# A change to a kernel

A Trainium2 kernel in raw Bass. Each change is traced through the code before it is run; then its result is given, and at the end why.

## The inputs

From the reference program:

~~~python
D_MODEL = 1024
BATCH = 1
SEQ = 256
DEPTH = 2
GRID_W = 64
CTX_LEN = 256
N_MOD = 9
D_FF = 2816
RMS_EPS = 1e-6
NEG_INF = -1e30
ROPE_THETA = 10000.0
N_MIX_GROUPS = 4
GROUP_W = D_MODEL // N_MIX_GROUPS
MIX_W = N_MIX_GROUPS * GROUP_W
MLA_HEADS = 4
MLA_NOPE = 64
MLA_ROPE = 32
MLA_V = GROUP_W // MLA_HEADS
MLA_Q_LORA = 256
MLA_KV_LORA = 128
MLA_QBLK = 128
NAT_HEADS = 4
NAT_HD = GROUP_W // NAT_HEADS
NAT_KR = 8
NAT_KC = 16
GDN_HEADS = 4
GDN_DK = 64
GDN_DV = GROUP_W // GDN_HEADS
GDN_CHUNK = 64
SSM_HEADS = 4
SSM_P = GROUP_W // SSM_HEADS
SSM_GROUPS = 2
SSM_STATE = 128
SSM_CHUNK = 128
CONV_K = 5
MLA_COLS = MLA_Q_LORA + MLA_KV_LORA + MLA_ROPE
NAT_COLS = 3 * GROUP_W
GDN_QK = GDN_HEADS * GDN_DK
GDN_QKV = 2 * GDN_QK + GDN_HEADS * GDN_DV
GDN_COLS = GDN_QKV + GROUP_W + 4 * GDN_HEADS
SSM_XBC = GROUP_W + 2 * SSM_GROUPS * SSM_STATE
SSM_COLS = GROUP_W + SSM_XBC + 2 * SSM_HEADS
IN_COLS = MLA_COLS + NAT_COLS + GDN_COLS + SSM_COLS
~~~

The reference program's inputs, by name, type and shape:

~~~text
x: float32 [1, 256, 1024]
c: float32 [1, 1024]
ctx: float32 [1, 256, 1024]
c_ctx: float32 [1024]
w_mod: float32 [2, 1024, 9216]
b_mod: float32 [2, 9216]
norm_g: float32 [2, 6, 1024]
ffn1_w1: float32 [2, 1024, 2816]
ffn1_w3: float32 [2, 1024, 2816]
ffn1_w2: float32 [2, 2816, 1024]
ffn2_w1: float32 [2, 1024, 2816]
ffn2_w3: float32 [2, 1024, 2816]
ffn2_w2: float32 [2, 2816, 1024]
w_in: float32 [2, 1024, 3256]
w_out: float32 [2, 1024, 1024]
mla_gq: float32 [2, 256]
mla_gkv: float32 [2, 128]
mla_wuq: float32 [2, 256, 384]
mla_wukv: float32 [2, 128, 512]
mla_gout: float32 [2, 256]
nat_rpb: float32 [2, 4, 15, 31]
nat_gout: float32 [2, 256]
gdn_conv_w: float32 [2, 5, 768]
gdn_a_log: float32 [2, 2, 4]
gdn_dt_bias: float32 [2, 2, 4]
gdn_gnorm: float32 [2, 64]
ssm_conv_w: float32 [2, 5, 768]
ssm_conv_b: float32 [2, 768]
ssm_a_log: float32 [2, 2, 4]
ssm_dt_bias: float32 [2, 2, 4]
ssm_d: float32 [2, 4]
ssm_gnorm: float32 [2, 256]
~~~

## The kernel

This version passes the check below. Parts that the changes do not touch are left out, as marked.

~~~python
from contextlib import ExitStack
import numpy as np
import concourse.bass as bass
from concourse import mybir
F32 = mybir.dt.float32
F32R = mybir.dt.float32r
ALU = mybir.AluOpType
ACT = mybir.ActivationFunctionType
AX = mybir.AxisListType.X
P = 128
RING = 4
SLOT = 8 * 272
EPS = 1e-6
NEG = -1e30
LEVELS = (5, 6)
C_IDENT, C_ONES, C_TRI, C_NEG, C_HALF, C_NATM = 0, 128, 256, 512, 768, 896
C_COS, C_SIN, C_ROT, C_PAIR, C_LEV = 960, 1216, 1472, 1504, 1536
C_FLIP = C_LEV + 2 * len(LEVELS) * P
C_DIR = C_FLIP + P
C_SEL = C_DIR + 2
C_TILE = C_SEL + 2
C_SPREAD = C_TILE + 4
C_END = C_SPREAD + 2 * P
def constants(grid_w, window, theta, rope, lat):
# ... lines 25 to 40 left out
    first = np.clip(q - window // 2, 0, grid_w - window)
# ... lines 42 to 66 left out
def trunk(nc, out, consts, x, c, ctx, c_ctx, w_mod, b_mod, norm_g, ffn1_w1, ffn1_w3, ffn1_w2,
# ... lines 68 to 70 left out
    LAYERS, D, _ = w_in.shape
    KC = D // P
    FF = ffn1_w1.shape[2]
    FB = FF // P
    LAT, CTX = x.shape[1], ctx.shape[1]
    T = LAT + CTX
    HALF = CTX
# ... lines 78 to 80 left out
    ROWS, RW = 4, 64
    NT = T // P
    MLA_SCALE, NAT_SCALE, GDN_SCALE = 96 ** -0.5, 64 ** -0.5, 64 ** -0.5
    PARTS = 2
    HB = FB // PARTS
    MOD_PIECES = NMOD * D // 256
    IN_PIECES = [[(1184, 256)], [(1440, 256)], [(1696, 256)], [(1952, 272)], [(2224, 256), (3248, 8)],
                 [(2480, 256)], [(2736, 256)], [(2992, 256)], [(0, 256)], [(256, 160)], [(416, 256)],
                 [(672, 256)], [(928, 256)]]
# ... lines 90 to 96 stand in the diff
    MOD_AFTER = {("up0", 0, 0): ("ffn0", 0), ("up1", 0, 0): ("ffn1", 0)}
    GAP_BEFORE = {("in", 0): ("gap0", 0), ("up0", 0, 1): ("gap1", 0), ("up0", 1, 0): ("gap2", 0),
                  ("in", 1): ("gap0", 1)}
    for l in range(LAYERS):
        stages += [((name, l, 0), count, True) for name, count in FFN_PIECES]
# ... lines 102 to 104 left out
    PIECES, SPLIT, SPLIT_PIECE = {}, [], []
# ... lines 106 to 110 left out
    for name, count, is_split in stages:
        for j in range(count):
# ... lines 113 to 115 left out
            if name in GAP_BEFORE and j == 0:
                for _ in range(MOD_PLAN[GAP_BEFORE[name]]):
                    next_piece(GAP_BEFORE[name], False)
# ... lines 119 to 125 stand in the diff
        if place is None or not 1 <= j <= MOD_PLAN[place]:
            return None
        return MOD_FIRST[place] + j - 1
    es = ExitStack()
    with es:
        ARENA = 30336
# ... lines 132 to 135 left out
        uT = sb("uT", [P, KC, T])
        cst_at = -(-nc.sbuf_base // 32) * 32
        cst = sb("cst", [P, C_END])
        ident_r = nc.alloc_sbuf_tensor_at("ident_r", [P, P], F32R, offset=cst_at + 4 * C_HALF)
        negmask_r = nc.alloc_sbuf_tensor_at("negmask_r", [P, 2, P], F32R, offset=cst_at + 4 * C_NEG)
        xT = sb("xT", [P, KC, T])
        ring = sb("ring", [P, RING, SLOT])
        prm = sb("prm", [P, LAYERS, 196])
        gpar = sb("gpar", [P, LAYERS, 36])
# ... lines 145 to 147 left out
        scT = sb("scT", [P, 2 * KC + 32])
# ... lines 149 to 155 left out
        ps = [es.enter_context(nc.psum_tensor(f"bank{b}", [P, 512], F32)) for b in range(8)]
        sems = {}
        def sem(name):
            if name not in sems:
                sems[name] = es.enter_context(nc.semaphore(name))
            return sems[name]
        ident = cst[:, C_IDENT:C_IDENT + P]
# ... lines 163 to 166 left out
        def view(at, *shape, parts=slice(0, P)):
            n = int(np.prod(shape))
            v = arena[parts, at:at + n]
            if len(shape) == 1:
                return v
            names = "abcd"[:len(shape)]
            return v.rearrange(f"p ({' '.join(names)}) -> p {' '.join(names)}",
                               **{k: s for k, s in zip(names, shape)})
        def rounded(name, at, *shape):
            return nc.alloc_sbuf_tensor_at(name, [P, *shape], F32R, offset=arena_at + 4 * at)
        uh, ul = rounded("uh", 0, KC, T), rounded("ul", 4096, KC, T)
        wh, wl = rounded("wh", 8192, 2, 2048), rounded("wl", 12288, 2, 2048)
        hh, hl = rounded("hh", 16384, HB, T), rounded("hl", 22016, HB, T)
        uTh, ul_in = rounded("uTh", ARENA, KC, T), rounded("ul_in", 15488, KC, T)
        wh_in, wl_in = rounded("wh_in", 19584, 2, SLOT), rounded("wl_in", 23936, 2, SLOT)
        sq = view(16384, KC, T)
        silu_t = view(27648, 2, T)
        sq_in, u_in = view(8192, KC, T), view(0, KC, T)
# ... lines 185 to 198 left out
        CIN = 4
# ... lines 200 to 233 left out
        tmp_s = view(27744, 2, 256)
        sc_s = uT[:, 4:6, :]
        xdt = uT[:, 6, :].rearrange("p (d n) -> p d n", d=2)
# ... lines 237 to 247 stand in the diff
        met = sem("met")
        def meeting(eng):
            count = [0]
            def meet():
                count[0] += 1
                eng.drain().then_inc(met, 1)
                eng.wait_ge(met, 4 * count[0])
            return meet
        def linked(eng, s):
            count = [0]
            def link(ins):
                count[0] += 1
                ins.then_inc(s, 1)
                eng.wait_ge(s, count[0])
# ... lines 262 to 269 left out
        row_copied, row_turned, mod_copied = sem("row_copied"), sem("row_turned"), sem("mod_copied")
        head_in = sem("head_in")
        cond_turned, cond_ready = sem("cond_turned"), sem("cond_ready")
        params_in, mla_w_in, nat_bias_in = sem("params_in"), sem("mla_w_in"), sem("nat_bias_in")
        setup_t, setup_copied = sem("setup_t"), sem("setup_copied")
        mod_ready = sem("mod_ready")
        x_ready, x_squared, x_scaled = sem("x_ready"), sem("x_squared"), sem("x_scaled")
        u_dve, u_act = sem("u_dve"), sem("u_act")
        sums_ready, rms_ready = sem("sums_ready"), sem("rms_ready")
# ... lines 279 to 283 left out
        UNITS = []
# ... lines 285 to 323 left out
        POST_BANK, PRE_BANK = 5, 4
# ... lines 325 to 330 left out
        def pre_halves(l, j):
            return halves(l, j == 2)
# ... lines 333 to 338 left out
        def wait_x(eng, q, m):
            if m in POOL_ADDS:
                eng.wait_ge(x_added, len(POOL_ADDS) * q + POOL_ADDS.index(m) + 1)
            else:
                eng.wait_ge(x_ready, (KC - len(POOL_ADDS)) * q + m + 1 - sum(a < m for a in POOL_ADDS))
# ... lines 344 to 355 left out
        def squares_of(j):
            return sq_in if j == 1 else sq
# ... lines 358 to 378 left out
        def _(sp):
            def piece(n, srcs):
                if n >= RING:
                    before = SPLIT[n - RING]
                    if before is None:
                        sp.wait_ge(mods_done, MOD_PIECE.index(n - RING) + 1)
                    else:
                        sp.wait_ge(wl_ready, before + 1)
                for dst, src in srcs:
                    sp.dma_start(dst, src).then_inc(weights_landed[n % RING], 16)
            def cols(n, k, w):
                return ring[:, n % RING, 0:k * w].rearrange("p (k w) -> p k w", k=k)
            def mod_piece(g):
                l, p = divmod(g, MOD_PIECES)
                n = MOD_PIECE[g]
                src = rows(w_mod[l])[:, :, p * 256:(p + 1) * 256]
                piece(n, [(cols(n, KC, 256)[:, h:h + 4, :], src[:, h:h + 4, :]) for h in (0, 4)])
            def mod_pieces(place, first=0, last=None):
                if place not in MOD_PLAN:
                    return
                for g in range(MOD_FIRST[place] + first, MOD_FIRST[place] + (last or MOD_PLAN[place])):
                    mod_piece(g)
            def up_srcs(w1, w3, part):
                def srcs(p, n):
                    dst = ring[:, n % RING, 0:2048].rearrange("p (w k n) -> p w k n", w=2, k=KC)
# ... lines 404 to 406 left out
            def down_srcs(w2, part):
                def srcs(p, n):
                    dst = cols(n, HB, P)
# ... lines 410 to 412 left out
            def ffn(l, f, w1, w3, w2):
                for part in range(PARTS):
                    up, down = up_srcs(rows(w1[l]), rows(w3[l]), part), down_srcs(rows(w2[l]), part)
                    for j, n in enumerate(PIECES[f"up{part}", l, f]):
                        piece(n, up(j, n))
                        if j == 0:
# ... lines 419 to 461 stand in the diff
                for j, ranges in enumerate(IN_PIECES):
                    n = PIECES["in", l][j]
                    dst = cols(n, KC, IN_WIDTH[j])
# ... lines 465 to 475 left out
                sp.dma_start(mlaw[:, 768:1280], mla_wukv[l]).then_inc(mla_w_in, 16)
                mod_pieces(("mix", l), last=RING)
                sp.wait_ge(pieces_done, SPLIT[PIECES["in", l][-1]] + 1)
                with nc.allow_non_contiguous_dma(reason="Toeplitz expansion of the window bias"):
                    for t in range(2):
                        for rq in range(2):
                            for h in range(NH):
                                at = ((l * NH + h) * 15 + 7 - (2 * t + rq)) * 31 + 15 - (RW - 1)
                                src = bass.AP(nat_rpb.tensor, at, [(1, RW), (31, ROWS), (1, RW)])
                                dst = natb[rq * RW:(rq + 1) * RW, t, h, :].rearrange("p (r k) -> p r k", r=ROWS)
                                sp.dma_start(dst, src).then_inc(nat_bias_in, 16)
                mod_pieces(("mix", l), first=RING)
                for j in range(OUT_PIECES):
                    n = PIECES["out", l][j]
                    dst = cols(n, KC, 256)
                    piece(n, [(dst[:, h:h + 4, :], wo[:, h:h + 4, j * 256:(j + 1) * 256]) for h in (0, 4)])
                ffn(l, 1, ffn2_w1, ffn2_w3, ffn2_w2)
            sp.wait_ge(sem("out_copied"), 4)
            sp.dma_start(out.rearrange("b (t p) n -> p (b t) n", p=P), view(0, 2, D)).then_inc(sem("stored"), 16)
            sp.wait_ge(sem("stored"), 16)
        @block.tensor
        def _(pe):
# ... lines 498 to 518 stand in the diff
                    turned = pe.matmul(bank[:, 256 + 2 * b:258 + 2 * b], mod_row[:, b * P:(b + 1) * P],
                                       cst[:, C_SEL:C_SEL + 2], start=True, stop=True)
# ... lines 521 to 532 stand in the diff
                def bank(g):
                    return ps[banks[(g - first) % len(banks)]]
                for g in range(first, last):
                    mod_product(g, bank(g), g if g == first else max(g - len(banks) + 1, first))
                    if g > first and len(banks) == 2:
                        mod_turn(g - 1, bank(g - 1))
                    if g == last - 1 or len(banks) == 1:
                        mod_turn(g, bank(g))
            def spread(n, bank, hs):
                pe.wait_ge(inverse_ready, n + 1)
                at = quadrants(hs)
                for i in tiles_of(hs):
                    last = pe.matmul(bank[:, i * P:(i + 1) * P],
                                     cst[at, C_TILE + i:C_TILE + i + 1].to_broadcast([P - at.start, P]),
                                     inverse[at, :], start=True, stop=True)
                last.then_inc(inverse_spread, 1)
            def token_sums(bank, squares, hs, first, last):
                for i in tiles_of(hs):
# ... lines 551 to 556 stand in the diff
                    pe.wait_ge(x_squared, 8 * (3 * l + j) + m + 1)
                    done = token_sums(ps[PRE_BANK], squares_of(j)[:, m, :], hs, m == 0, m == KC - 1)
                    if m == 2 and second[0] is not None:
                        mod_product(*second, second[0])
                    if m == 5 and second[0] is not None:
                        mod_turn(*second)
                done.then_inc(sums_ready, 1)
                if third[0] is not None:
                    mod_product(*third, third[0] - 1)
                spread(6 * l + 2 * j, ps[PRE_BANK], hs)
                if third[0] is not None:
                    mod_turn(*third)
            def postnorm(l, j, first):
# ... lines 570 to 576 left out
                token_sums(ps[POST_BANK], ysq_of(j), hs, False, True).then_inc(sums_ready, 1)
# ... lines 578 to 580 left out
            def gap(l, j):
                first, second, third = gap_mods(l, j)
# ... lines 583 to 590 left out
            def ffn(l, f, hs):
# ... lines 592 to 594 left out
                for part in range(PARTS):
                    g0 = FB * i + HB * part
                    for j, n in enumerate(PIECES[f"up{part}", l, f]):
                        b = SPLIT[n] % 2
                        pe.wait_ge(wl_ready, SPLIT[n] + 1)
# ... lines 600 to 603 left out
                        for g, k in order:
                            if fresh and g == 0:
                                wait_low(pe, l, 2 * f, k)
                            ws = slice((g * KC + k) * P, (g * KC + k + 1) * P)
                            last = split_product(ps[2 * (j % 2) + g][:, t0:T], (wh[:, b, ws], wl[:, b, ws]),
# ... lines 609 to 614 stand in the diff
                            mod_product(ffn_mod(l, f, part, j), ps[6], ffn_mod(l, f, part, j))
                    for j, n in enumerate(PIECES[f"down{part}", l, f]):
                        b = SPLIT[n] % 2
                        pe.wait_ge(wl_ready, SPLIT[n] + 1)
# ... lines 619 to 626 left out
            def proj(l):
                def product(n, k):
                    kind, j, c0, w, dest = UNITS[n]
# ... lines 630 to 641 left out
                pe.wait_ge(wl_ready, SPLIT[PIECES["in", l][0]] + 1)
# ... lines 643 to 649 left out
                for n in range(2, NU):
                    j = UNITS[n][1]
                    if j != UNITS[n - 1][1]:
                        pe.wait_ge(wl_ready, SPLIT[PIECES["in", l][j]] + 1)
# ... lines 654 to 926 left out
            def scan(l):
                for n in range(NT):
# ... lines 929 to 984 left out
                    pe.wait_ge(mod_copied, mods[1])
# ... lines 986 to 1024 left out
            def store():
                for m in range(KC):
                    wait_x(pe, 3 * LAYERS - 1, m)
                for t in range(2):
                    for i in range(2):
                        for m in range(4):
                            last = pe.transpose(ps[2 * t + i][:, m * P:(m + 1) * P],
                                                xT[:, 4 * i + m, CTX + t * P:CTX + (t + 1) * P], ident)
# ... lines 1033 to 1045 stand in the diff
                proj(l)
                meet()
                chunks(l)
# ... lines 1049 to 1058 left out
            store()
        @block.scalar
        def _(act):
# ... lines 1062 to 1080 stand in the diff
                    act.wait_ge(row_turned, g)
                A(mod_row[:, :], bank[:, 256:512], ACT.Copy).then_inc(row_copied, 1)
            def mod_column_out(g, bank):
                l, p = divmod(g, MOD_PIECES)
                act.wait_ge(row_turned, g + 1)
                A(modT[:, l, 2 * p:2 * p + 2, :], bank[:, 256:260].rearrange("p (b v) -> p b v", b=2),
                  ACT.Copy).then_inc(mod_copied, 1)
            def mod_work(first, last, banks=(6,)):
                def bank(g):
                    return ps[banks[(g - first) % len(banks)]]
                for g in range(first, last):
                    if g > first and len(banks) == 2:
                        mod_column_out(g - 1, bank(g - 1))
                    mod_row_out(g, bank(g))
                    if g == last - 1 or len(banks) == 1:
                        mod_column_out(g, bank(g))
            def round_piece(n, floats, high=wh):
                act.wait_ge(weights_landed[n % RING], 32 * (n // RING + 1))
                if SPLIT[n] >= 2:
                    act.wait_ge(pieces_done, SPLIT[n] - 1)
                A(high[:, SPLIT[n] % 2, 0:floats], ring[:, n % RING, 0:floats], ACT.Copy).then_inc(wh_ready, 1)
            def norm(n, bank, hs):
                act.wait_ge(sums_ready, n + 1)
                at = quadrants(hs)
                A(root[at, :], bank[at, 0:P], ACT.Sqrt, bias=epsc[at, 0:1], scale=1.0 / D).then_inc(rms_ready, 1)
# ... lines 1106 to 1114 left out
            def load_sqrt():
                A(small[:, 60:61], epsc[:, 0:1], ACT.Sqrt)
            def round_next(l, j):
# ... lines 1118 to 1120 left out
                if j2 == 1:
                    act.wait_ge(pieces_done, SPLIT[PIECES["down1", l, 0][-1]] + 1)
                    round_piece(PIECES["in", l2][0], KC * IN_WIDTH[0], wh_in)
                else:
                    round_piece(PIECES["up0", l2, j2 // 2][0], 2048)
            def prenorm(l, j, second=(None, None), third=(None, None)):
# ... lines 1127 to 1136 stand in the diff
                    if m == KC - 1 and second[0] is not None:
                        mod_column_out(*second)
# ... lines 1139 to 1144 stand in the diff
                        act.wait_ge(x_scaled, 8 * p + m + 1)
                        A(u[:, m, 0:CTX], u[:, m, 0:CTX], ACT.Identity, scale=gpre[:, j, m, 0:1],
                          bias=modT[:, l, 3 * j * KC + m, 0:1]).then_inc(u_act, 1)
                    act.wait_ge(u_dve, 8 * p + m + 1)
                    if 0 in hs:
                        act.wait_ge(u_act, 8 * p + m + 1)
                    A(high[:, m, t0:T], u[:, m, t0:T], ACT.Copy).then_inc(uh_ready, 1)
                    if m == 1 and third[0] is not None:
                        mod_column_out(*third)
            def gap(l, j):
                first, second, third = gap_mods(l, j)
# ... lines 1156 to 1165 left out
            def ffn(l, f, hs):
                t0 = HALF * hs[0]
                i = 2 * l + f
                for part in range(PARTS):
                    up, down = PIECES[f"up{part}", l, f], PIECES[f"down{part}", l, f]
                    g0 = FB * i + HB * part
                    for j in range(HB):
# ... lines 1173 to 1179 left out
                        act.wait_ge(gated, g0 + j + 1 + GATE_CREDIT)
                        A(hh[:, j, t0:T], silu_t[:, j % 2, t0:T], ACT.Copy).then_inc(hh_ready, 1)
                        if j and ffn_mod(l, f, part, j - 1) is not None:
# ... lines 1183 to 1188 stand in the diff
                        if j < KC - 1:
                            round_piece(down[j + 1], HB * P)
                        elif part + 1 < PARTS:
                            round_piece(PIECES[f"up{part + 1}", l, f][0], 2048)
# ... lines 1193 to 1196 left out
            def proj(l):
# ... lines 1198 to 1209 left out
                for n, (kind, j, c0, w, (to, b)) in enumerate(UNITS):
# ... lines 1211 to 1215 left out
                    if to == "cin":
# ... lines 1217 to 1219 left out
                        dst, src = cin[:, b % CIN, s0:2, 2:258], bank[:, :].rearrange("p (s n) -> p s n", s=2)[:, s0:2]
                    elif to == "krT":
                        dst, src = krT[64:96, :], bank[64:96, :]
                    elif to in ("cT", "nqkT"):
                        t0 = first_of(l, (to, b))
                        dst, src = {"cT": cT, "nqkT": nqkT}[to][:, b, t0:T], bank[:, t0:T]
                        scale = NAT_SCALE if to == "nqkT" and b < 2 else 1.0
                    else:
                        c1 = 256 if gates_only(l, (to, b)) else 0
                        dst = {"zgG": zgG, "zgS": zgS, "natv": natv}[to][:, b, c1:w]
                        src = bank[:, 0:w - c1]
                    A(dst, src, ACT.Copy, scale=scale).then_inc(proj_copied, 1)
# ... lines 1232 to 1382 left out
            def levels(l):
                def spread(dst, src, t):
                    for q in range(4):
                        o = slice(32 * q, 32 * q + 32)
                        at = src[o, :, :].rearrange("p x (d t h) -> p d t h x", d=2, t=NT)
                        last = A(dst.rearrange("p d (h n) -> p d h n", h=NH)[o, :, :, o], at[:, :, t], ACT.Copy)
                    return last
# ... lines 1390 to 1397 left out
                for t in range(NT):
                    w0 = (l * NT + t) * 2
                    for s in range(NLV):
                        c0 = w0 * NLV + 2 * s
                        for d in range(2):
                            act.wait_ge(sem("p1_ready"), c0 + d + 1)
                            A(P1[:, d, :], ps[2 + d][:, :], ACT.Copy).then_inc(sem("p1_copied"), 1)
# ... lines 1405 to 1429 left out
            def out_proj(l, hs):
                t0 = HALF * hs[0]
                for j in range(OUT_PIECES):
                    round_piece(PIECES["out", l][j], 2048)
                    if j == 0:
                        for m in range(KC):
                            A(uh[:, m, t0:T], uT[:, m, t0:T], ACT.Copy).then_inc(uh_ready, 1)
# ... lines 1437 to 1442 left out
            def store():
                for i in range(4):
                    act.wait_ge(sem("out_turned"), i + 1)
                    A(view(i * 512, 512), ps[i][:, :], ACT.Copy).then_inc(sem("out_copied"), 1)
            act.wait_ge(cond_turned, 1)
# ... lines 1448 to 1459 stand in the diff
                proj(l)
                meet()
                chunks(l)
# ... lines 1463 to 1473 left out
        def _(dve):
            meet = meeting(dve)
            link = linked(dve, sem("dve_link"))
            V = nc.vector
            TT, STT, TS = V.tensor_tensor, V.scalar_tensor_tensor, V.tensor_scalar
# ... lines 1479 to 1484 left out
            def setup():
                V.memset(epsc[:, 0:1], EPS)
                V.memset(epsc[:, 1:2], EPS * GDN_SCALE ** -2).then_inc(sem("const_set"), 1)
                for n in range(GATE_CREDIT):
                    V.memset(small[:, 52 + n:53 + n], 0.0).then_inc(gated, 1)
                    V.memset(small[:, 54 + n:55 + n], 0.0).then_inc(hl_ready, 1)
                for n in range(Y_CREDIT):
# ... lines 1492 to 1507 stand in the diff
                dve.wait_ge(mod_copied, MOD_PIECES * l + 12 * j + 8)
                both = modT[:, l, 3 * j * KC:(3 * j + 2) * KC, :]
                link(TT(both, both, wide(prm[:, l, 3 * j * KC:(3 * j + 2) * KC], 2), ALU.add))
                g = wide(prm[:, l, 72 + 2 * j * KC:72 + (2 * j + 1) * KC], 2)
                link(STT(gpre[:, j], part(l, 3 * j + 1), 1.0, g, ALU.add, ALU.mult))
                V.memset(small[:, 58:59], 0.0).then_inc(mod_ready, 1)
            def post_gains(l, j):
                dve.wait_ge(mod_copied, MOD_PIECES * l + 12 * j + 12)
# ... lines 1516 to 1519 left out
            def norm(n, hs):
                dve.wait_ge(rms_ready, n + 1)
                at = quadrants(hs)
                V.reciprocal(inverse[at, :], root[at, :]).then_inc(inverse_ready, 1)
            def split_in(l, j):
# ... lines 1525 to 1535 stand in the diff
                        if p:
                            wait_x(dve, p - 1, m)
                        TT(u[:, m, t0:T], xT[:, m, t0:T], ps[PRE_BANK][:, t0:T], ALU.mult).then_inc(x_scaled, 1)
                        dve.wait_ge(x_scaled, 8 * p + m + 1)
                        TS(u[:, m, CTX:T], u[:, m, CTX:T], gpre[:, j, m, 1:2],
                           modT[:, l, 3 * j * KC + m, 1:2], ALU.mult, ALU.add).then_inc(u_dve, 1)
                    if m % 2 == 1:
                        b = m - 1
                        dve.wait_ge(uh_ready, split_before(l, j) + b + 1)
                        TT(low[:, b, t0:T], u[:, b, t0:T], high[:, b, t0:T].bitcast(F32), ALU.subtract
                           ).then_inc(ul_ready, 1)
            def y_block(q, j, m, y1, y, t0):
# ... lines 1548 to 1550 left out
                dst = yacc if m == 0 else ysq_of(j)
                TT(dst[:, t0:T], y, y, ALU.mult).then_inc(y_sq, 1)
# ... lines 1553 to 1555 left out
            def postnorm(l, j, hs):
# ... lines 1557 to 1560 left out
                for m in range(KC + 1):
                    if m < KC:
                        y = uT[:, m, t0:T]
                        dve.wait_ge(y_gained, KC * q + m + 1)
                        TT(y, y, ps[POST_BANK][:, t0:T], ALU.mult).then_inc(y_scaled, 1)
                    if m and m - 1 not in POOL_ADDS:
                        dve.wait_ge(y_scaled, KC * q + m)
                        x = xT[:, m - 1, t0:T]
                        TT(x, x, uT[:, m - 1, t0:T], ALU.add).then_inc(x_ready, 1)
            def ffn(l, f, hs):
# ... lines 1571 to 1573 left out
                for part in range(PARTS):
                    up, down = PIECES[f"up{part}", l, f], PIECES[f"down{part}", l, f]
                    g0 = FB * i + HB * part
                    for j in range(HB):
                        if j < HB - 1:
                            split_rest(up[j + 1], 2048)
                        else:
                            split_rest(down[0], HB * P)
                        dve.wait_ge(pieces_done, SPLIT[up[j]] + 1)
                        dve.wait_ge(silu_done, g0 + j + 1)
                        ht = silu_t[:, j % 2, t0:T]
# ... lines 1585 to 1590 stand in the diff
                        if j < KC - 1:
                            split_rest(down[j + 1], HB * P)
                        elif part + 1 < PARTS:
                            split_rest(PIECES[f"up{part + 1}", l, f][0], 2048)
                        dve.wait_ge(pieces_done, SPLIT[down[j]] + 1)
                        y = uT[:, j, t0:T]
                        bank = ps[Y_BANKS[j % 2]][:, t0:T]
                        if part == 0:
                            V.tensor_copy(y, bank).then_inc(y_copied, 1)
# ... lines 1600 to 1604 left out
            def conv(l):
                dve.wait_ge(pads_zero, l + 1)
                for j in range(len(IN_PIECES)):
                    if j + 1 < len(IN_PIECES):
                        split_in(l, j + 1)
                    for b in [unit[4][1] for unit in UNITS if unit[1] == j and unit[4][0] == "cin"]:
                        dve.wait_ge(proj_copied, NU * l + CIN_UNIT[b] + 1)
                        s0 = first_of(l, ("cin", b)) // CTX
                        src = cin[:, b % CIN, s0:2, :]
                        dst = convT[:, b, :].rearrange("p (s n) -> p s n", s=2)[:, s0:2]
# ... lines 1615 to 1941 left out
            def add_out(n, ts, out_tm, from_state, within, tmp, egc, done):
                for d in range(2):
                    o = slice(d * 256, d * 256 + 256)
                    first = n % 2 == 0
                    dst = out_tm[:, ts[d], :]
# ... lines 1947 to 1955 left out
                last.then_inc(done, 1)
            def out_proj(l, hs):
# ... lines 1958 to 1965 left out
                for m in range(KC):
                    if m % 2 == 0 and m // 2 + 1 < OUT_PIECES:
                        split_rest(PIECES["out", l][m // 2 + 1], 2048)
                    dve.wait_ge(y_mixed, 8 * l + m + 1)
                    y = uT[:, m, t0:T]
                    V.tensor_copy(y, ps[Y_BANKS[m % 2]][:, t0:T]).then_inc(y_copied, 1)
# ... lines 1972 to 1981 stand in the diff
                meet()
                chunks(l)
                attention(l)
# ... lines 1985 to 1992 left out
        def _(pool):
            meet = meeting(pool)
# ... lines 1995 to 2001 left out
            def split_first(n, floats, parts=(wh, wl)):
                pool.wait_ge(wh_ready, SPLIT[n] + 1)
                pool.wait_ge(wl_ready, SPLIT[n])
                high, low = parts
                b = SPLIT[n] % 2
                G.tensor_tensor(low[:, b, 0:floats], ring[:, n % RING, 0:floats],
                                high[:, b, 0:floats].bitcast(F32), ALU.subtract).then_inc(wl_ready, 1)
            def postnorm(l, j, hs):
                t0 = HALF * hs[0]
                for m in POOL_ADDS:
                    pool.wait_ge(y_scaled, KC * (3 * l + j) + m + 1)
                    x = xT[:, m, t0:T]
                    G.tensor_tensor(x, x, uT[:, m, t0:T], ALU.add).then_inc(x_added, 1)
            def low_rest(l, j, t0, u, high, low):
                for m in range(1, KC, 2):
                    pool.wait_ge(uh_ready, split_before(l, j) + m + 1)
                    G.tensor_tensor(low[:, m, t0:T], u[:, m, t0:T], high[:, m, t0:T].bitcast(F32), ALU.subtract
                                    ).then_inc(ul_pool, 1)
# ... lines 2020 to 2028 stand in the diff
                split_first(PIECES["in", l][0], KC * IN_WIDTH[0], (wh_in, wl_in))
                postnorm(l, 0, post_halves(l, 0))
                prenorm(l, 1)
# ... lines 2032 to 2103 left out
    consts = constants(grid_w=64, window=16, theta=10000.0, rope=32, lat=inputs['x'].shape[1])
# ... lines 2105 to 2110 left out
~~~

## The check

Each version is built for the chip and then run in the instruction-level simulator with its race detector on. The run must end, and the outputs must be finite and agree with the reference within bounds. A version can fail by a data race, a semaphore race, a deadlock, NaN or inf, wrong values, a read of memory that it has not written, or a refusal by the build. The simulator fills memory that was never written with NaN and refuses most reads of bytes that still belong to an earlier tile.

## Change 1, to the kernel above

~~~diff
--- before.py
+++ after.py
@@ -90,7 +90,7 @@
     IN_WIDTH = [sum(w for _, w in ranges) for ranges in IN_PIECES]
     OUT_PIECES = D // 256
     FFN_PIECES = [(f"{way}{part}", count) for part in range(PARTS) for way, count in (("up", HB), ("down", KC))]
-    MOD_PLAN = {("start", 0): 8, ("ffn0", 0): 9, ("ffn1", 0): 3, ("gap0", 0): 3, ("mix", 0): 27, ("gap1", 0): 3,
+    MOD_PLAN = {("start", 0): RING, ("spare", 0): 4, ("ffn0", 0): 9, ("ffn1", 0): 3, ("gap0", 0): 3, ("mix", 0): 27, ("gap1", 0): 3,
                 ("gap2", 0): 3, ("gap0", 1): 3, ("mix", 1): 13}
     assert sum(MOD_PLAN.values()) == LAYERS * MOD_PIECES
     stages = [(("start", 0), MOD_PLAN["start", 0], False)]
@@ -119,7 +119,7 @@
     MOD_FIRST, MOD_PIECE = {}, []
     for place, count in MOD_PLAN.items():
         MOD_FIRST[place] = len(MOD_PIECE)
-        MOD_PIECE += PIECES[place]
+        MOD_PIECE += PIECES.get(place, [None] * count)
     FIRST_PIECES = [PIECES[name][0] for name in PIECES if name[0] in ("up0", "in")]
     def ffn_mod(l, f, part, j):
         place = MOD_AFTER.get((f"up{part}", l, f))
@@ -237,11 +237,13 @@
         xdc = uT[:, 7, :].rearrange("p (d n) -> p d n", d=2)
         fin_sq = view(20576, 2, NT, 256)
         xin = view(0, NT, D)
-        prow = view(4096, LAYERS, 2, P)
-        crow = view(4608, P)
+        prow = view(29184, LAYERS, 2, P)
+        crow = view(29696, P)
+        spare = view(8192, 4, 2048)
         uTf = uT[:, :, :].rearrange("p k t -> p (k t)")
-        HEAD_DMAS, PARAM_DMAS = 4, 1 + NT + LAYERS * 17
-        START_EARLY = 8
+        HEAD_DMAS, MOD_PARAM_DMAS, PARAM_DMAS = 4, LAYERS * 2, 2 + LAYERS * 15
+        START_MODS = MOD_PLAN["start", 0] + MOD_PLAN["spare", 0]
+        SETUP_AFTER, X_BANKS = 9, (4, 2, 3, 5, 6, 7, 2, 3)
         def rows(w):
             return w.rearrange("(k p) n -> p k n", p=P)
         weights_landed = [sem(f"weights_landed{s}") for s in range(RING)]
@@ -419,43 +421,54 @@
                             mod_pieces(GAP_BEFORE.get((f"up{part}", l, f)))
                         if ffn_mod(l, f, part, j) is not None:
                             mod_piece(ffn_mod(l, f, part, j))
+                        if (l, f, part, j) == (0, 0, 0, 4):
+                            params()
                     for j, n in enumerate(PIECES[f"down{part}", l, f]):
                         piece(n, down(j, n))
-            sp.dma_start(cst[:, 0:C_LEV], consts[:, 0:C_LEV]).then_inc(head_in, 16)
-            sp.dma_start(cst[:, C_FLIP:C_END], consts[:, C_FLIP:C_END]).then_inc(head_in, 16)
+            sp.dma_start(cst[:, 0:C_TRI], consts[:, 0:C_TRI]).then_inc(head_in, 16)
+            sp.dma_start(cst[:, C_DIR:C_END], consts[:, C_DIR:C_END]).then_inc(head_in, 16)
             sp.dma_start(crow[0:8, :], c_ctx.rearrange("(k p) -> k p", p=P)).then_inc(head_in, 16)
             sp.dma_start(crow[8:16, :], c[0].rearrange("(k p) -> k p", p=P)).then_inc(head_in, 16)
-            mod_pieces(("start", 0), last=RING)
             for t in range(NT):
                 src = (ctx if t < 2 else x)[0, (t % 2) * P:(t % 2 + 1) * P, :]
-                sp.dma_start(xin[:, t, :], src).then_inc(params_in, 16)
-            dmas = NT
+                sp.dma_start(xin[:, t, :], src).then_inc(sem("x_in"), 16)
+            mod_pieces(("start", 0))
             for l in range(LAYERS):
-                a, b = prow[:, l, 0, :], prow[:, l, 1, :]
-                rows_of = [(a[0:72], b_mod[l].rearrange("(m p) -> m p", p=P)),
-                           (a[72:120], norm_g[l].rearrange("j (m p) -> (j m) p", p=P)),
-                           (b[0:30], gdn_conv_w[l].rearrange("k (m p) -> (k m) p", p=P)),
-                           (b[30:60], ssm_conv_w[l].rearrange("k (m p) -> (k m) p", p=P)),
-                           (b[60:66], ssm_conv_b[l].rearrange("(m p) -> m p", p=P)),
-                           (b[66:68], mla_gq[l].rearrange("(m p) -> m p", p=P)),
-                           (b[68:69], mla_gkv[l].rearrange("(m p) -> m p", p=P)),
-                           (b[69:71], mla_gout[l].rearrange("(m p) -> m p", p=P)),
-                           (b[71:73], nat_gout[l].rearrange("(m p) -> m p", p=P)),
-                           (b[73:75], ssm_gnorm[l].rearrange("(m p) -> m p", p=P)),
-                           (b[75:76, 0:64], gdn_gnorm[l].rearrange("(m p) -> m p", p=64)),
-                           (b[75:76, 64:128], gdn_gnorm[l].rearrange("(m p) -> m p", p=64))]
-                for at, gp, sp_ in ((0, gdn_dt_bias, ssm_dt_bias), (16, gdn_a_log, ssm_a_log)):
-                    for kind, par in enumerate((gp, sp_)):
-                        dst = gpar[:, l, at:at + 16].rearrange("p (d k h) -> p d k h", d=2, k=2)[:, :, kind, :]
-                        rows_of.append((dst, par[l].partition_broadcast(P)))
-                rows_of.append((gpar[:, l, 32:36], ssm_d[l].partition_broadcast(P)))
-                for dst, src in rows_of:
-                    sp.dma_start(dst, src).then_inc(params_in, 16)
-                dmas += len(rows_of)
-            sp.dma_start(cst[:, C_LEV:C_FLIP], consts[:, C_LEV:C_FLIP]).then_inc(params_in, 16)
-            dmas += 1
-            assert dmas == PARAM_DMAS
-            mod_pieces(("start", 0), first=RING)
+                a = prow[:, l, 0, :]
+                for dst, src in ((a[0:72], b_mod[l].rearrange("(m p) -> m p", p=P)),
+                                 (a[72:120], norm_g[l].rearrange("j (m p) -> (j m) p", p=P))):
+                    sp.dma_start(dst, src).then_inc(sem("mod_params_in"), 16)
+            for i in range(MOD_PLAN["spare", 0]):
+                g = MOD_FIRST["spare", 0] + i
+                src = rows(w_mod[0])[:, :, g * 256:(g + 1) * 256]
+                dst = spare[:, i, :].rearrange("p (k w) -> p k w", k=KC)
+                for h in (0, 4):
+                    sp.dma_start(dst[:, h:h + 4, :], src[:, h:h + 4, :]).then_inc(sem(f"spare_landed{i}"), 16)
+            def params():
+                dmas = 2
+                sp.dma_start(cst[:, C_TRI:C_LEV], consts[:, C_TRI:C_LEV]).then_inc(params_in, 16)
+                sp.dma_start(cst[:, C_LEV:C_DIR], consts[:, C_LEV:C_DIR]).then_inc(params_in, 16)
+                for l in range(LAYERS):
+                    b = prow[:, l, 1, :]
+                    rows_of = [(b[0:30], gdn_conv_w[l].rearrange("k (m p) -> (k m) p", p=P)),
+                               (b[30:60], ssm_conv_w[l].rearrange("k (m p) -> (k m) p", p=P)),
+                               (b[60:66], ssm_conv_b[l].rearrange("(m p) -> m p", p=P)),
+                               (b[66:68], mla_gq[l].rearrange("(m p) -> m p", p=P)),
+                               (b[68:69], mla_gkv[l].rearrange("(m p) -> m p", p=P)),
+                               (b[69:71], mla_gout[l].rearrange("(m p) -> m p", p=P)),
+                               (b[71:73], nat_gout[l].rearrange("(m p) -> m p", p=P)),
+                               (b[73:75], ssm_gnorm[l].rearrange("(m p) -> m p", p=P)),
+                               (b[75:76, 0:64], gdn_gnorm[l].rearrange("(m p) -> m p", p=64)),
+                               (b[75:76, 64:128], gdn_gnorm[l].rearrange("(m p) -> m p", p=64))]
+                    for at, gp, sp_ in ((0, gdn_dt_bias, ssm_dt_bias), (16, gdn_a_log, ssm_a_log)):
+                        for kind, par in enumerate((gp, sp_)):
+                            dst = gpar[:, l, at:at + 16].rearrange("p (d k h) -> p d k h", d=2, k=2)[:, :, kind, :]
+                            rows_of.append((dst, par[l].partition_broadcast(P)))
+                    rows_of.append((gpar[:, l, 32:36], ssm_d[l].partition_broadcast(P)))
+                    for dst, src in rows_of:
+                        sp.dma_start(dst, src).then_inc(params_in, 16)
+                    dmas += len(rows_of)
+                assert dmas == PARAM_DMAS
             for l in range(LAYERS):
                 ffn(l, 0, ffn1_w1, ffn1_w3, ffn1_w2)
                 wi, wo = rows(w_in[l]), rows(w_out[l])
@@ -498,21 +511,21 @@
             meet = meeting(pe)
             def landed(n):
                 pe.wait_ge(weights_landed[n % RING], 32 * (n // RING + 1))
-            def setup():
-                pe.wait_ge(params_in, 16 * PARAM_DMAS)
-                pe.wait_ge(mod_copied, START_EARLY)
-                for l in range(LAYERS):
-                    for r, (at, n) in enumerate(((0, 120), (120, 76))):
-                        last = pe.transpose(ps[0][:, l * 196 + at:l * 196 + at + n], prow[0:n, l, r, :],
-                                            ident[0:n, 0:n])
-                last.then_inc(setup_t, 1)
+            def setup_x():
+                pe.wait_ge(sem("x_in"), 16 * NT)
                 for m in range(KC):
-                    if m == 6:
-                        pe.wait_ge(setup_copied, 1)
+                    if m >= 6:
+                        pe.wait_ge(sem("x_copied"), m - 4)
                     for t in range(NT):
-                        last = pe.transpose(ps[(2 + m) % 8][:, t * P:(t + 1) * P],
+                        last = pe.transpose(ps[X_BANKS[m]][:, t * P:(t + 1) * P],
                                             xin[:, t, m * P:(m + 1) * P], ident)
                     last.then_inc(setup_t, 1)
+            def setup_params(r, bank):
+                width = (120, 76)[r]
+                for l in range(LAYERS):
+                    last = pe.transpose(bank[:, l * width:(l + 1) * width], prow[0:width, l, r, :],
+                                        ident[0:width, 0:width])
+                last.then_inc(sem("params_turned"), 1)
             def mod_turn(g, bank):
                 pe.wait_ge(row_copied, g + 1)
                 for b in range(2):
@@ -521,12 +534,18 @@
                 turned.then_inc(row_turned, 1)
             def mod_product(g, bank, bank_free):
                 n = MOD_PIECE[g]
-                landed(n)
+                if n is None:
+                    i = g - MOD_FIRST["spare", 0]
+                    pe.wait_ge(sem(f"spare_landed{i}"), 32)
+                    weights = spare[:, i, :]
+                else:
+                    landed(n)
+                    weights = ring[:, n % RING, :]
                 if bank_free:
                     pe.wait_ge(mod_copied, bank_free)
                 for k in range(KC):
                     at = slice(32 * (k % 4), 32 * (k % 4) + 32)
-                    product = pe.matmul(bank[at, 256:512], scT[:, 2 * k:2 * k + 32], ring[:, n % RING, k * 256:(k + 1) * 256],
+                    product = pe.matmul(bank[at, 256:512], scT[:, 2 * k:2 * k + 32], weights[:, k * 256:(k + 1) * 256],
                                         start=k < 4, stop=k >= 4)
                 product.then_inc(mods_done, 1)
             def mod_work(first, last, banks=(6,)):
@@ -551,6 +570,11 @@
                     done = pe.matmul(bank[32 * i:32 * i + 32, 0:P], ones[:, 0:32], squares[:, i * P:(i + 1) * P],
                                      start=first, stop=last)
                 return done
+            def start_sums():
+                for m in range(KC):
+                    pe.wait_ge(x_squared, m + 1)
+                    done = token_sums(ps[PRE_BANK], squares_of(0)[:, m, :], (0, 1), m == 0, m == KC - 1)
+                done.then_inc(sums_ready, 1)
             def prenorm(l, j, second=(None, None), third=(None, None)):
                 hs = pre_halves(l, j)
                 for m in range(KC):
@@ -609,6 +633,9 @@
                                                  (uh[:, k, t0:T], ul[:, k, t0:T]), k == 0, k == KC - 1)
                             if k == KC - 1:
                                 last.then_inc((w1_done, pieces_done)[g], 1)
+                        if (l, f, part, j) == (0, 0, 0, SETUP_AFTER):
+                            pe.wait_ge(params_in, 16 * PARAM_DMAS)
+                            setup_params(1, ps[POST_BANK])
                         if j and ffn_mod(l, f, part, j - 1) is not None:
                             mod_turn(ffn_mod(l, f, part, j - 1), ps[6])
                         if ffn_mod(l, f, part, j) is not None:
@@ -1033,13 +1060,16 @@
                         last.then_inc(sem("out_turned"), 1)
             pe.wait_ge(head_in, 16 * HEAD_DMAS)
             pe.transpose(ps[1][:, 0:16], crow[0:16, :], ident[0:16, 0:16]).then_inc(cond_turned, 1)
+            setup_x()
             pe.wait_ge(cond_ready, 1)
-            mod_work(0, START_EARLY, banks=(6, 0))
-            setup()
-            meet()
-            mod_work(START_EARLY, MOD_PLAN["start", 0], banks=(6, 0))
-            prenorm(0, 0)
-            pe.wait_ge(mod_copied, MOD_PLAN["start", 0])
+            mod_work(0, 4, banks=(0, 1))
+            start_sums()
+            pe.wait_ge(sem("mod_params_in"), 16 * MOD_PARAM_DMAS)
+            setup_params(0, ps[2])
+            mod_work(4, 6, banks=(0, 1))
+            spread(0, ps[PRE_BANK], (0, 1))
+            mod_work(6, START_MODS, banks=(0, 1))
+            pe.wait_ge(mod_copied, START_MODS)
             for l in range(LAYERS):
                 ffn(l, 0, pre_halves(l, 0))
                 gap(l, 0)
@@ -1062,19 +1092,18 @@
             meet = meeting(act)
             link = linked(act, sem("act_link"))
             A = nc.scalar.activation
-            def setup():
+            def setup_mod_params():
+                act.wait_ge(sem("params_turned"), 1)
+                A(prm[:, :, 0:120], ps[2][:, 0:LAYERS * 120].rearrange("p (l n) -> p l n", l=LAYERS), ACT.Copy
+                  ).then_inc(sem("mod_params_set"), 1)
+            def setup_params():
+                act.wait_ge(sem("params_turned"), 2)
+                A(prm[:, :, 120:196], ps[POST_BANK][:, 0:LAYERS * 76].rearrange("p (l n) -> p l n", l=LAYERS), ACT.Copy
+                  ).then_inc(sem("params_set"), 1)
                 act.wait_ge(params_in, 16 * PARAM_DMAS)
-                act.wait_ge(sem("const_set"), 1)
-                act.wait_ge(setup_t, 1)
-                A(prm[:, :, :].rearrange("p l n -> p (l n)"), ps[0][:, 0:LAYERS * 196], ACT.Copy
-                  ).then_inc(setup_copied, 1)
-                for m in range(KC):
-                    act.wait_ge(setup_t, 2 + m)
-                    A(xT[:, m, :], ps[(2 + m) % 8][:, :], ACT.Copy).then_inc(setup_copied, 1)
                 A(ident_r[:, :], ident, ACT.Copy)
                 A(negmask_r[:, :, :], cst[:, C_NEG:C_NEG + 2 * P].rearrange("p (d n) -> p d n", d=2), ACT.Copy)
-                for l in range(LAYERS):
-                    link(A(gpar[:, l, 16:32], gpar[:, l, 16:32], ACT.Exp))
+                A(gpar[:, :, 16:32], gpar[:, :, 16:32], ACT.Exp).then_inc(sem("gpar_exp"), 1)
             def mod_row_out(g, bank):
                 act.wait_ge(mods_done, g + 1)
                 if g:
@@ -1127,10 +1156,8 @@
                 hs = pre_halves(l, j)
                 t0 = HALF * hs[0]
                 p = 3 * l + j
-                u, high = (u_in, uTh) if j == 1 else (uT, uh)
                 for m in range(KC):
-                    if p:
-                        wait_x(act, p - 1, m)
+                    wait_x(act, p - 1, m)
                     A(squares_of(j)[:, m, t0:T], xT[:, m, t0:T], ACT.Square).then_inc(x_squared, 1)
                     if m == 4 and second[0] is not None:
                         mod_row_out(*second)
@@ -1139,6 +1166,12 @@
                 norm(6 * l + 2 * j, ps[PRE_BANK], hs)
                 if third[0] is not None:
                     mod_row_out(*third)
+                prenorm_blocks(l, j, third)
+            def prenorm_blocks(l, j, third=(None, None)):
+                hs = pre_halves(l, j)
+                t0 = HALF * hs[0]
+                p = 3 * l + j
+                u, high = (u_in, uTh) if j == 1 else (uT, uh)
                 act.wait_ge(mod_ready, p + 1)
                 for m in range(KC):
                     if 0 in hs:
@@ -1183,6 +1216,8 @@
                             mod_column_out(ffn_mod(l, f, part, j - 1), ps[6])
                         if ffn_mod(l, f, part, j) is not None:
                             mod_row_out(ffn_mod(l, f, part, j), ps[6])
+                        if (l, f, part, j) == (0, 0, 0, SETUP_AFTER):
+                            setup_params()
                     if part == PARTS - 1:
                         load_sqrt()
                     for j in range(KC):
@@ -1448,12 +1483,15 @@
             act.wait_ge(sem("sc_zero"), 1)
             A(scT[:, 0:2 * KC].rearrange("p (k v) -> p v k", v=2), ps[1][:, 0:16].rearrange("p (v k) -> p v k", v=2),
               ACT.Silu).then_inc(cond_ready, 1)
-            mod_work(0, START_EARLY, banks=(6, 0))
-            setup()
-            meet()
-            mod_work(START_EARLY, MOD_PLAN["start", 0], banks=(6, 0))
+            act.wait_ge(sem("const_set"), 1)
+            load_sqrt()
+            mod_work(0, 4, banks=(0, 1))
+            setup_mod_params()
+            norm(0, ps[PRE_BANK], (0, 1))
+            mod_work(4, 6, banks=(0, 1))
+            mod_work(6, START_MODS, banks=(0, 1))
             round_piece(PIECES["up0", 0, 0][0], 2048)
-            prenorm(0, 0)
+            prenorm_blocks(0, 0)
             for l in range(LAYERS):
                 ffn(l, 0, pre_halves(l, 0))
                 gap(l, 0)
@@ -1492,16 +1530,24 @@
                     V.memset(small[:, 56 + n:57 + n], 0.0).then_inc(y_copied, 1)
             def split_rest(n, floats, parts=(wh, wl)):
                 dve.wait_ge(wh_ready, SPLIT[n] + 1)
-                if SPLIT[n] and SPLIT_PIECE[SPLIT[n] - 1] in FIRST_PIECES:
+                if SPLIT[n] > 1 and SPLIT_PIECE[SPLIT[n] - 1] in FIRST_PIECES:
                     dve.wait_ge(wl_ready, SPLIT[n])
                 at = ring[:, n % RING, 0:floats]
                 high, low = parts
                 b = SPLIT[n] % 2
                 TT(low[:, b, 0:floats], at, high[:, b, 0:floats].bitcast(F32), ALU.subtract
                    ).then_inc(wl_ready, 1)
+            def setup_x():
+                for m in range(KC + 1):
+                    if m < KC:
+                        dve.wait_ge(setup_t, m + 1)
+                        V.tensor_copy(xT[:, m, :], ps[X_BANKS[m]][:, :]).then_inc(sem("x_copied"), 1)
+                    if m:
+                        dve.wait_ge(sem("x_copied"), m)
+                        TT(sq[:, m - 1, :], xT[:, m - 1, :], xT[:, m - 1, :], ALU.mult).then_inc(x_squared, 1)
             def neg_a():
-                for l in range(LAYERS):
-                    link(TS(gpar[:, l, 16:32], gpar[:, l, 16:32], -1.0, None, ALU.mult))
+                dve.wait_ge(sem("gpar_exp"), 1)
+                TS(gpar[:, :, 16:32], gpar[:, :, 16:32], -1.0, None, ALU.mult).then_inc(sem("gpar_set"), 1)
             def part(l, i):
                 return modT[:, l, i * KC:(i + 1) * KC, :]
             def pre_gains(l, j):
@@ -1525,11 +1571,15 @@
                 split_rest(PIECES["in", l][j], KC * IN_WIDTH[j], (wh_in, wl_in))
             def prenorm(l, j):
                 hs = pre_halves(l, j)
+                n = 6 * l + 2 * j
+                pre_gains(l, j)
+                norm(n, hs)
+                prenorm_blocks(l, j)
+            def prenorm_blocks(l, j):
+                hs = pre_halves(l, j)
                 t0 = HALF * hs[0]
                 p, n = 3 * l + j, 6 * l + 2 * j
                 u, high, low = (u_in, uTh, ul_in) if j == 1 else (uT, uh, ul)
-                pre_gains(l, j)
-                norm(n, hs)
                 dve.wait_ge(inverse_spread, n + 1)
                 for m in range(KC + 1):
                     if m < KC:
@@ -1585,6 +1635,8 @@
                         TT(ht, ht, ps[2 * (j % 2) + 1][:, t0:T], ALU.mult).then_inc(gated, 1)
                         dve.wait_ge(hh_ready, g0 + j + 1)
                         TT(hl[:, j, t0:T], ht, hh[:, j, t0:T].bitcast(F32), ALU.subtract).then_inc(hl_ready, 1)
+                        if (l, f, part, j) == (0, 0, 0, SETUP_AFTER):
+                            neg_a()
                     if part == PARTS - 1:
                         post_gains(l, 2 * f)
                     for j in range(KC):
@@ -1972,10 +2024,15 @@
                     y_block(q, 1, m, y_before(l, 1) + m + 1, y, t0)
                 postnorm(l, 1, hs)
             setup()
-            meet()
-            neg_a()
+            setup_x()
+            norm(0, (0, 1))
+            dve.wait_ge(sem("mod_params_set"), 1)
+            pre_gains(0, 0)
+            split_rest(PIECES["up0", 0, 0][0], 2048)
+            prenorm_blocks(0, 0)
             for l in range(LAYERS):
-                prenorm(l, 0)
+                if l:
+                    prenorm(l, 0)
                 ffn(l, 0, pre_halves(l, 0))
                 prenorm(l, 1)
                 conv(l)
@@ -2020,9 +2077,9 @@
             def prenorm(l, j):
                 low_rest(l, j, HALF * pre_halves(l, j)[0], *((u_in, uTh, ul_in) if j == 1 else (uT, uh, ul)))
             G.memset(scT[:, :], 0.0).then_inc(sem("sc_zero"), 1)
-            meet()
             for l in range(LAYERS):
-                split_first(PIECES["up0", l, 0][0], 2048)
+                if l:
+                    split_first(PIECES["up0", l, 0][0], 2048)
                 if l:
                     postnorm(l - 1, 2, post_halves(l - 1, 2))
                 prenorm(l, 0)
~~~

### Trace

1. The hunks, in order.
   - `MOD_PLAN`: `start` 8 becomes 4, plus `spare` 4.
   - `MOD_PIECE` uses `PIECES.get(place, [None] * count)`.
   - Views: `prow` to 29184, `crow` to 29696, new `spare` at 8192; new DMA counts and `X_BANKS`.
   - SP: x loads on `x_in`, mod parameters on `mod_params_in`, `spare_landed{i}`, other parameters in `params()` at up piece 4.
   - PE: `setup_x`, `setup_params`, `mod_product` from `spare`, `start_sums`; start mods on banks 0 and 1; no `meet`.
   - ACT: `setup_mod_params`, late `setup_params`, split `prenorm`.
   - DVE: copies x, squares it, splits the first weight piece, late `neg_a`.
   - Pool: no `meet`, no first split for layer 0.

2. Counts. 4+4+9+3+3+27+3+3+3+13 = 72, and LAYERS * MOD_PIECES is 2 * 36 = 72. `start` and `spare` hold g 0–3 and 4–7, so `ffn0` still begins at g = 8. `PARAM_DMAS` is 2 + 2*15 = 32; `rows_of` holds 10 + 4 + 1 = 15. `mod_params_in` gets 4 DMAs against 16*4, and `x_in` 4 against 16*4. The head keeps four.

3. Ring numbering. Later pieces move down by four, one full turn of RING, so slot residues stay. Piece 4 waits `mods_done` >= `MOD_PIECE.index(0) + 1` = 1, piece 7 waits 4. `MOD_PIECE.index` looks for integers, so the `None` entries only keep g positions. `round_piece` of piece 4 waits 64 on slot 0: 32 from piece 0 and 32 from its own two DMAs. Consistent.

4. Arena. `xin` is 0–4096, over `uh`; `spare` is 8192–16384, exactly `wh` and `wl`; `sq` is 16384–20480; `prow` 29184–29696; `crow` 29696–29824, under ARENA 30336. `hl` ends at 22016 + 11*512 = 27648 and `silu_t` at 28672. Does rounding overwrite a live spare? ACT runs `mod_work(6, START_MODS)` first, whose last row waits `mods_done` 8, so all four spare products are read before `round_piece` writes `wh`. DVE writes `wl` after `wh_ready` 1. `uh` over `xin` is written after the same PE progress, since `setup_x` precedes the products. Other arena views are in left-out lines, so a neighbour of `prow` there cannot be checked.

5. X transposes. Banks for m = 0..7 are 4, 2, 3, 5, 6, 7, 2, 3. At m = 6, PE waits `x_copied` 2, which includes m = 1, the old user of bank 2. At m = 7 it waits 3, which covers m = 2 in bank 3. DVE copies m and squares m-1 after `x_copied` m, so the same-engine read has its wait. `start_sums` writes bank 4 only after `x_squared` 1, which follows the copy of m = 0. The pipeline closes without ACT.

6. Banks 0–2 at the start. `crow` goes into bank 1; ACT reads it before `cond_ready`, and PE waits that before products. In `mod_work(0, 4)`, g = 2 waits `mod_copied` 1 for bank 0, g = 3 waits 2 for bank 1; g = 4 waits 4 and g = 6 waits 6. `setup_params(0, ps[2])` follows `start_sums`, whose last wait `x_squared` 8 implies that m = 6 left bank 2. FFN uses banks 0–3 after `mod_copied` 8, and ACT read bank 2 before those columns. No conflict opens.

7. Could the start deadlock? PE runs mods 0–3, sums, first parameters, mods 4–5, `spread(0)`, mods 6–7. ACT runs mods 0–3, `setup_mod_params`, `norm(0)`, mods 4–5, mods 6–7. DVE runs `setup_x`, `norm(0)`, then `pre_gains`, which needs `mod_copied` 8. `spread` needs `inverse_ready` 1, which DVE gives before it waits for eight mods. With DVE's `norm` before `pre_gains`, no cycle exists. SP loads the spares without waiting on any engine.

8. `wl_ready`. Pool used to deliver piece 0; now DVE does. For the second piece SPLIT is 1, so `SPLIT[n] > 1` skips the self wait; both increments come from DVE, and the Trainium skill's ScalarE page on PSUM queues calls VectorE strict FIFO. They write different halves, `wl[:, 0]` and `wl[:, 1]`. Pool's later `split_first` waits `wl_ready` SPLIT[n], an unchanged total. `x_squared` likewise gets its first eight from DVE; ACT's next come only after `wait_x(act, p - 1, m)`, so the counts cannot mix.

9. The late parameters. SP issues `params()` after up piece 4, which does not need PE at j = 9. PE at j = 9 waits `params_in` 512, then turns 76 rows per layer into bank 5. All 76 rows are written: 30+30+6+2+1+2+2+2, then row 75 in two halves. FFN up uses banks 0–3 and mods use 6; bank 5 last held x block m = 3, copied by DVE long before. ACT's `setup_params` follows its mod row at j = 9, and PE has passed `setup_params(1)` before that product. DVE's `neg_a` waits `gpar_exp`; the up-10 split was already issued at the top of j = 9, so PE can go on.

10. `params_set` and `gpar_set` have no visible wait. Does `conv` read `prm` unordered? DVE waits `proj_copied` and earlier `hh_ready`, which ACT increments after the parameter copy. Does a later ACT increment cover an earlier ACT write? ACT is strict FIFO by the skill, though queue order alone is not a completion statement; `levels` uses the same form, returning only the `last` of four copies. `ident_r` and `negmask_r` have their likely readers past the surviving `meet`, whose `eng.drain()` completes earlier work. The exact readers are left out. This is a residual risk rather than a shown fault.

11. Removed `meet`. All four engines lose one, so `4 * count` stays balanced. Of the waits it supplied, `prm[:, :, 0:120]` now comes through `mod_params_set` and `xT` through DVE order and `x_copied`; `epsc` keeps `const_set`, and `scT` keeps `sc_zero` and `cond_ready`. The constants loaded first contain identity, ones, `C_SEL` and `C_TILE`, which the start code reads; `C_FLIP` and `C_LEV` arrive with `params_in`.

12. Legality. `spare` matmul operands are F32 SBUF slices like the ring's; PSUM copies are on DVE and ACT in F32; the transposes' widths 240 and 152 columns fit a 512-column bank.

13. No printed line gives a failure. The riskiest new access is the weight rounding over `spare`, closed by `act.wait_ge(mods_done, g + 1)` at g = 7; the next is the unwaited `params_set`, covered by later ACT increments and the `meet` drain. The forecast is a pass, with some doubt for left-out readers of the parameters and arena neighbours of `prow`.

Verdict before the run: it passes the check (chance of passing: 74 in 100).

### Result

The version passed the check. It also gave the right result on a Trainium2 chip.

## Why change 1 passed

A near version failed with a data race:

~~~text
PsumBankConflict: PSUM bank conflict (core 0): PE WRITE(bank4) and the earlier DVE READ(bank4) both use PSUM bank 4, partitions 0-31, and nothing orders them: the earlier instruction is DVE instruction #12 and engine PE is only synchronized with DVE instructions through #11.
Prior Instruction I-16034 : DVE TensorCopy wait:S[setup_t]>=3 out=[dt.float32@xT_set+1024:[[4096, 128], [1, 512]]] in=[dt.float32@bank4_set:[[512, 128], [1, 512]]]  update:S[x_copied]++1
[cut]
~~~

From that version to this one:

~~~diff
--- before.py
+++ after.py
@@ -244,5 +244,5 @@
         HEAD_DMAS, MOD_PARAM_DMAS, PARAM_DMAS = 4, LAYERS * 2, 2 + LAYERS * 15
         START_MODS = MOD_PLAN["start", 0] + MOD_PLAN["spare", 0]
-        SETUP_AFTER = 9
+        SETUP_AFTER, X_BANKS = 9, (4, 2, 3, 5, 6, 7, 2, 3)
         def rows(w):
             return w.rearrange("(k p) n -> p k n", p=P)
@@ -516,7 +516,7 @@
                 for m in range(KC):
                     if m >= 6:
-                        pe.wait_ge(sem("x_copied"), m - 5)
+                        pe.wait_ge(sem("x_copied"), m - 4)
                     for t in range(NT):
-                        last = pe.transpose(ps[2 + m % 6][:, t * P:(t + 1) * P],
+                        last = pe.transpose(ps[X_BANKS[m]][:, t * P:(t + 1) * P],
                                             xin[:, t, m * P:(m + 1) * P], ident)
                     last.then_inc(setup_t, 1)
@@ -1542,5 +1542,5 @@
                     if m < KC:
                         dve.wait_ge(setup_t, m + 1)
-                        V.tensor_copy(xT[:, m, :], ps[2 + m % 6][:, :]).then_inc(sem("x_copied"), 1)
+                        V.tensor_copy(xT[:, m, :], ps[X_BANKS[m]][:, :]).then_inc(sem("x_copied"), 1)
                     if m:
                         dve.wait_ge(sem("x_copied"), m)
~~~

The easiest place to break was PSUM bank 4, which is both a landing bank for the x transposes and `PRE_BANK`, where `start_sums` writes. PE enters it on `pe.wait_ge(x_squared, m + 1)`, at first 1. DVE issues copy 0, copy 1, square 0, copy 2, so `x_squared` 1 proves only copies 0 and 1.

In the near version `2 + m % 6` put m = 2 in bank 4, and PE's other waits, `m - 5`, reached only `x_copied` 2. The message agrees: the prior read is the copy with `wait:S[setup_t]>=3` into `xT_set+1024` (m = 2), DVE #12, while PE is synchronized through #11, likely square 0. The PE write to partitions 0-31 is likely the i = 0 matmul of `token_sums`.

Here `X_BANKS` is (4, 2, 3, 5, 6, 7, 2, 3). Bank 4 holds m = 0, and square 0 waits `x_copied` 1, so the old reader has finished. The reuse waits had to move too: m = 6 takes bank 2 from m = 1 and needs `x_copied` 2; m = 7 takes bank 3 from m = 2 and needs 3, which `m - 4` gives.

The rule, that two engines touching one bank and quadrant must be ordered, is in the message and the Trainium skill's PSUM page.

The trace in hindsight. The forecast was right. Step 5 decided it: it worked out both reuse waits and saw that the first write to bank 4 follows the copy of m = 0. Step 13 ranked the rounding over `spare` as riskiest instead; the near run points to bank 4.

Step 8 is false in its source: "ScalarE page on PSUM queues". The strict FIFO statement stands on the PSUM page.

Step 10 rested on left-out readers of `ident_r` and `negmask_r`, and step 4 on left-out arena views. The pass settles for the simulator that no unordered access was reported there; the chip run shows only a right result.

To carry over. When start-up transposes are spread over PSUM banks that a following reduction also uses, match the reduction's first wait to the exact copy that empties its bank, and recompute each reuse wait for the new bank order.
